# Modulated two-stage transformer with attention, gated mixing and feed-forward layers

A Trainium2 kernel in raw Bass, and a series of changes to it. Each change is traced through the code, then its result is given.

The kernel streams weight slots, in the order of `plan`, through the `raw` ring. ACT and DVE split each one into a high half in `WH` and a low half in `WL`, and PE forms each weight product in `groups` and `wide` from three matmuls per k tile, into one of six rotating PSUM banks. `Program` keeps one instruction list and one counting semaphore per engine; each counted operation returns a token, and later operations wait on the tokens of what they read or overwrite. `take` hands out a bank with its last reader's token, and `t_use` guards each weight buffer. Each `slot` call also runs one `ada_step`, which accumulates a modulation vector on DVE in `aacc` and reduces it on PE. Scoped buffers are reused between phases after `P.barrier()`.

## The inputs

The reference program's inputs, by name, type and shape:

~~~text
x: float32 [1, 512, 1024]
c: float32 [1, 1024]
ada_w: float32 [2, 1024, 9216]
ada_b: float32 [2, 9216]
norm_g: float32 [2, 3, 1024]
ffn_w_in: float32 [2, 2, 1024, 5632]
ffn_w_out: float32 [2, 2, 2816, 1024]
mix_w_in: float32 [2, 1024, 4376]
cmp_pe: float32 [2, 2, 32, 64]
cmp_w1: float32 [2, 2, 32, 64, 128]
cmp_w2: float32 [2, 2, 128, 64]
gm_ln_g: float32 [2, 512]
gm_ln_b: float32 [2, 512]
gm_ws: float32 [2, 8, 128, 128]
gm_bs: float32 [2, 8, 128]
proj_a: float32 [2, 512, 1024]
proj_b: float32 [2, 512, 1024]
w_out: float32 [2, 1024, 1024]
final_g: float32 [1024]
c_2: float32 [1, 1024]
ctx_2: float32 [1, 256, 1024]
c_ctx_2: float32 [1024]
w_ada_2: float32 [2, 1024, 6144]
b_ada_2: float32 [2, 6144]
g_mix_pre_2: float32 [2, 1024]
g_mix_post_2: float32 [2, 1024]
g_mlp_pre_2: float32 [2, 1024]
g_mlp_post_2: float32 [2, 1024]
w_pool_2: float32 [1, 4, 256, 256]
pool_scale_2: float32 [1, 1024]
w_qkv_2: float32 [1, 1024, 1536]
g_q_2: float32 [1, 128]
g_k_2: float32 [1, 128]
w_o_2: float32 [1, 1024, 1024]
w_mlp_in_2: float32 [2, 1024, 4096]
w_mlp_out_2: float32 [2, 4096, 1024]
~~~

## The kernel

This version passes the check below. Parts that the changes do not touch are left out, as marked.

~~~python
from contextlib import ExitStack
import numpy as np
import concourse.bass as bass
from concourse import mybir
F32 = mybir.dt.float32
F32R = mybir.dt.float32r
BF16 = mybir.dt.bfloat16
ALU = mybir.AluOpType
ACT = mybir.ActivationFunctionType
AX = mybir.AxisListType.X
D = 1024
KT = 8
S = 512
C = 256
NF = 22
NF2 = 32
EPS = 1e-6
ENGINES = ("pe", "act", "dve", "pool", "sp")
def ffn_chunks(nf):
    out, at = [], 0
    while at < nf:
        out.append((at, min(4, nf - at)))
        at += 4
    return out
def plan():
    out = []
    def cols(a, idx, r0, nk, c0, n, w):
        for c in range(c0, c0 + n, w):
            out.append((a, idx, r0, nk, c, min(w, c0 + n - c)))
    def ffn1(l, j):
        cs = ffn_chunks(NF)
        for i, (f0, nf) in enumerate(cs):
            for p in range(0, nf, 2):
                out.append(("ffn_w_in", (l, j), 0, KT, (f0 + p) * 128, 256))
                out.append(("ffn_w_in", (l, j), 0, KT, (NF + f0 + p) * 128, 256))
            for g0, ng in ([cs[i - 1]] if i else []) + ([(f0, nf)] if i == len(cs) - 1 else []):
                cols("ffn_w_out", (l, j), g0 * 128, ng, 0, D, 2048 // ng)
    def ffn2(l):
        cs = ffn_chunks(NF2)
        for i, (f0, nf) in enumerate(cs):
            cols("w_mlp_in_2", (l,), 0, KT, f0 * 128, nf * 128, 256)
            for g0, ng in ([cs[i - 1]] if i else []) + ([(f0, nf)] if i == len(cs) - 1 else []):
                cols("w_mlp_out_2", (l,), g0 * 128, ng, 0, D, 2048 // ng)
    for l in range(2):
        ffn1(l, 0)
        cols("mix_w_in", (l,), 0, KT, 512, 768, 256)
        cols("mix_w_in", (l,), 0, KT, 0, 512, 256)
        out.append(("mix_w_in", (l,), 0, KT, 1280, 24))
        out.append(("cmp_w1", (l, 0), 0, 16, 0, 128))
        out.append(("cmp_w1", (l, 1), 0, 16, 0, 128))
        cols("mix_w_in", (l,), 0, KT, 1304, 1024, 256)
        for m in range(4):
            out.append(("mix_w_in", (l,), 0, KT, 2328 + 256 * m, 256))
            out.append(("proj_a", (l,), 0, 4, 256 * m, 256))
            out.append(("mix_w_in", (l,), 0, KT, 3352 + 256 * m, 256))
            out.append(("proj_b", (l,), 0, 4, 256 * m, 256))
        cols("w_out", (l,), 0, KT, 0, D, 256)
        ffn1(l, 1)
    out.append(("w_pool_2", (0,), 0, 8, 0, 256))
    ffn2(0)
    out.append(("w_pool_2", (0,), 0, 8, 0, 256))
    ffn2(0)
    cols("w_qkv_2", (0,), 0, KT, 1024, 512, 256)
    cols("w_qkv_2", (0,), 0, KT, 0, 1536, 256)
    cols("w_o_2", (0,), 0, KT, 0, D, 256)
    ffn2(1)
    return out
def ada_plan():
    out = [(1, l, m, True, False) for l in range(2) for m in range(9)]
    out += [(2, 0, m, True, True) for m in range(6)]
    out += [(2, 1, m, True, m < 2) for m in range(6)]
    return out
VEC = {}
def vec_layout():
    at, out = 0, {}
    for name, n in (("norm_g", 48), ("ada_b", 144), ("final_g", 8), ("b_ada_2", 96), ("g_mix_pre_2", 16),
                    ("g_mix_post_2", 16), ("g_mlp_pre_2", 16), ("g_mlp_post_2", 16), ("pool_scale_2", 8),
                    ("g_q_2", 1), ("g_k_2", 1), ("c", 8), ("c_2", 8), ("c_ctx_2", 8)):
        out[name] = at
        at += n
    return out, at
class Program:
    def __init__(self, nc, ctx):
        self.nc, self.ctx = nc, ctx
        self.queue = {e: [] for e in ENGINES}
        self.count = {e: 0 for e in ENGINES}
        self.sem = {e: ctx.enter_context(nc.semaphore("s_" + e)) for e in ENGINES}
        self.seen = {e: {} for e in ENGINES}
        self.dma_sems = {}
        self.n = 0
    def wait(self, e, *tokens):
        for t in tokens:
            if t is None:
                continue
            if isinstance(t, list):
                self.wait(e, *t)
                continue
            key, sem, val = t
            if self.seen[e].get(key, 0) < val:
                self.seen[e][key] = val
                self.queue[e].append(lambda g, sem=sem, val=val: g.wait_ge(sem, val))
    def op(self, e, fn, *tokens):
        self.wait(e, *tokens)
        self.count[e] += 1
        self.queue[e].append(lambda g, fn=fn, s=self.sem[e]: fn(g).then_inc(s, 1))
        return (e, self.sem[e], self.count[e])
    def quiet(self, e, fn, *tokens):
        self.wait(e, *tokens)
        self.queue[e].append(fn)
    def last(self, e):
        return (e, self.sem[e], self.count[e]) if self.count[e] else None
    def dma(self, e, name, out, in_, *tokens):
        self.wait(e, *tokens)
        if name not in self.dma_sems:
            self.dma_sems[name] = [self.ctx.enter_context(self.nc.semaphore("d_" + name)), 0]
        d = self.dma_sems[name]
        d[1] += 16
        self.queue[e].append(lambda g, s=d[0]: g.dma_start(out, in_).then_inc(s, 16))
        return ("d_" + name, d[0], d[1])
    def everyone(self):
        return [self.last(e) for e in ("pe", "act", "dve", "pool")]
    def barrier(self):
        now = self.everyone()
        for e in ENGINES:
            self.wait(e, now)
    def emit(self, block):
        def run(e):
            def body(g):
                for f in self.queue[e]:
                    f(g)
            return body
        block.tensor(run("pe"))
        block.scalar(run("act"))
        block.vector(run("dve"))
        block.gpsimd(run("pool"))
        block.sync(run("sp"))
def build(nc, A, out):
    ctx = ExitStack()
    P = Program(nc, ctx)
    slots = plan()
    adas = ada_plan()
    VEC, NV = vec_layout()
    names = [0]
    def sb(scope, name, shape, dt=F32):
        names[0] += 1
        return scope.enter_context(nc.sbuf_tensor(f"{name}_{names[0]}", shape, dt))
    with ctx:
        h = sb(ctx, "h", [128, KT, S])
        nH = sb(ctx, "nH", [128, KT, S], F32R)
        nL = sb(ctx, "nL", [128, KT, S], F32R)
        NR, NW, NA = 3, 3, 2
        raw = [sb(ctx, f"raw{i}", [128, 2048]) for i in range(NR)]
        WH = [sb(ctx, f"WH{i}", [128, 2048], F32R) for i in range(NW)]
        WL = [sb(ctx, f"WL{i}", [128, 2048], F32R) for i in range(NW)]
        araw = [sb(ctx, f"araw{i}", [128, 1024]) for i in range(NA)]
        aacc = [sb(ctx, f"aacc{i}", [128, 1024]) for i in range(2)]
        vec = sb(ctx, "vec", [128, NV])
        cs = sb(ctx, "cs", [128, 24])
        mods = sb(ctx, "mods", [128, 38 * 8])
        der = sb(ctx, "der", [128, 2, 32])
        ident = sb(ctx, "ident", [128, 128])
        ones = sb(ctx, "ones", [128, 128])
        epsc = sb(ctx, "epsc", [128, 1])
        tiny = sb(ctx, "tiny", [128, 64])
        banks = [ctx.enter_context(nc.psum_tensor(f"ps{i}", [128, 512], F32)) for i in range(8)]
        class Banks(dict):
            def __init__(self):
                super().__init__({b: None for b in range(8)})
                self.order = list(range(6))
            def __setitem__(self, b, token):
                super().__setitem__(b, token)
                if b < 6:
                    if b in self.order:
                        self.order.remove(b)
                    self.order.append(b)
        bank_free = Banks()
        def take():
            b = bank_free.order.pop(0)
            return b, bank_free[b]
        def mm(out_, lhsT, rhs, start, stop, *tokens, inc=False, **kw):
            f = lambda g: g.matmul(out_, lhsT, rhs, start=start, stop=stop, **kw)
            if inc:
                return P.op("pe", f, *tokens)
            P.quiet("pe", f, *tokens)
        def tr(out_, in_, idn, *tokens, inc=False):
            f = lambda g: g.transpose(out_, in_, idn)
            if inc:
                return P.op("pe", f, *tokens)
            P.quiet("pe", f, *tokens)
        def act(out_, in_, func, *tokens, **kw):
            return P.op("act", lambda g: g.activation(out_, in_, func, **kw), *tokens)
        def tt(out_, a, b, op, *tokens, e="dve"):
            return P.op(e, lambda g: g.tensor_tensor(out_, a, b, op), *tokens)
        def ts(out_, a, s1, s2, op0, op1, *tokens, e="dve"):
            if s2 is None:
                return P.op(e, lambda g: g.tensor_scalar(out_, a, s1, None, op0), *tokens)
            return P.op(e, lambda g: g.tensor_scalar(out_, a, s1, s2, op0, op1), *tokens)
        def stt(out_, a, s, b, op0, op1, *tokens):
            return P.op("dve", lambda g: g.scalar_tensor_tensor(out=out_, in0=a, scalar=s, in1=b, op0=op0, op1=op1),
                        *tokens)
        def cp(e, out_, in_, *tokens):
            if e == "act":
                return act(out_, in_, ACT.Copy, *tokens)
            return P.op(e, lambda g: g.tensor_copy(out_, in_), *tokens)
# ... lines 205 to 212 left out
        def V(name, i=0, n=8):
            return vec[:, VEC[name] + i:VEC[name] + i + n]
# ... lines 215 to 218 left out
        W = A["wst"]
# ... lines 220 to 222 left out
        t_lo = [None] * len(slots)
        t_use = [None] * len(slots)
        def load(k):
            n = slots[k][3] * slots[k][5]
            src = W[offs[k]:offs[k] + 128 * n].rearrange("(p n) -> p n", p=128)
            free = [t_hi[k - NR], t_lo[k - NR]] if k >= NR else None
            t_raw[k] = P.dma("sp", f"raw{k % NR}", raw[k % NR][:, 0:n], src, free)
        def split(k):
            n = slots[k][3] * slots[k][5]
            free = t_use[k - NW] if k >= NW else None
            r, a, b = raw[k % NR], WH[k % NW], WL[k % NW]
            t_hi[k] = act(a[:, 0:n], r[:, 0:n], ACT.Copy, t_raw[k], free)
            t_lo[k] = tt(b[:, 0:n], r[:, 0:n], a[:, 0:n].bitcast(F32), ALU.subtract, t_raw[k], free, t_hi[k])
        def advance():
            done_ = next((i for i in range(st["used"] + 1) if i == st["used"] or t_use[i] is None))
            while st["split"] < min(done_ + NW, len(slots)):
                while st["loaded"] < min(st["split"] + NR, len(slots)):
                    if st["loaded"] >= NR and t_lo[st["loaded"] - NR] is None:
                        break
                    load(st["loaded"])
                    st["loaded"] += 1
                split(st["split"])
                st["split"] += 1
            while st["loaded"] < min(st["split"] + NR, len(slots)):
                load(st["loaded"])
                st["loaded"] += 1
        def slot(want):
            k = st["used"]
            assert slots[k][0] == want, (slots[k], want)
            advance()
            st["used"] += 1
            ada_step()
            _, _, _, nk, _, nc_ = slots[k]
            hi = WH[k % NW][:, 0:nk * nc_].rearrange("p (k c) -> p k c", k=nk)
            lo = WL[k % NW][:, 0:nk * nc_].rearrange("p (k c) -> p k c", k=nk)
            return k, hi, lo, [t_hi[k], t_lo[k]]
        def done(k, tok):
            t_use[k] = tok
        mod_col, c_ = {}, 0
        for b_, l_, m_, a1, a2 in adas:
            mod_col[(b_, l_, m_, 0)] = c_
            c_ += 8
            if a2:
                mod_col[(b_, l_, m_, 1)] = c_
                c_ += 8
        assert c_ <= 38 * 8
        ad = dict(step=0, loaded=0, pend=[])
        t_araw, t_aread, t_acc = {}, {}, [None, None]
        t_red = [None, None]
        acc_i = [0]
        t_mod = {}
        cur = {}
        def ada_load(j):
            t_araw[j] = P.dma("sp", f"araw{j % NA}", araw[j % NA][:, :], A["ast"][j], t_aread.get(j - NA))
        def ada_flush():
            for b, psb, t_pe, m, bias in ad["pend"]:
                t = tt(mods[:, m:m + 8], banks[b][:, 0:8], bias, ALU.add, t_pe)
                bank_free[b] = t
                t_mod[m] = t
            ad["pend"] = []
        def ada_step():
            j = ad["step"]
            if j >= 8 * len(adas):
                ada_flush()
                return
            while ad["loaded"] < min(8 * len(adas), j + NA):
                ada_load(ad["loaded"])
                ad["loaded"] += 1
            b_, l_, m_, a1, a2 = adas[j // 8]
            kt = j % 8
            if kt == 1:
                ada_flush()
            w = araw[j % NA]
            kinds = [0, 1] if a2 else [0]
            for q in kinds:
                if kt == 0:
                    cur[q] = acc_i[0]
                    acc_i[0] = (acc_i[0] + 1) % 2
                a = cur[q]
                col = (0 if b_ == 1 else 8 + 8 * q) + kt
                if kt == 0:
                    t = ts(aacc[a][:, :], w[:, :], cs[:, col:col + 1], None, ALU.mult, None, t_araw[j], t_red[a])
                else:
                    t = stt(aacc[a][:, :], w[:, :], cs[:, col:col + 1], aacc[a][:, :], ALU.mult, ALU.add,
                            t_araw[j], t_acc[a])
                t_acc[a] = t
            t_aread[j] = t
            ad["step"] += 1
            if kt == 7:
                for q in kinds:
                    a = cur[q]
                    b, free = take()
                    for f in range(8):
                        t_pe = mm(banks[b][:, f:f + 1], aacc[a][:, f * 128:f * 128 + 128], ones[:, 0:1], True, True,
                                  free, t_acc[a], inc=(f == 7))
                    t_red[a] = t_pe
                    bias = V("ada_b", l_ * 72 + m_ * 8) if b_ == 1 else V("b_ada_2", l_ * 48 + m_ * 8)
                    ad["pend"].append((b, None, t_pe, mod_col[(b_, l_, m_, q)], bias))
        def mod(b_, l_, m_, q=0):
            m = mod_col[(b_, l_, m_, q)]
            while m not in t_mod:
                if any(p[3] == m for p in ad["pend"]):
                    ada_flush()
                else:
                    ada_step()
            return mods[:, m:m + 8], t_mod[m]
        der_i = [0]
        der_read = [None, None]
        def scaled_gain(g, b_, l_, m_, q=0):
            sh, t1 = mod(b_, l_, m_, q)
            sc, t2 = mod(b_, l_, m_ + 1, q)
            i = der_i[0]
            der_i[0] = 1 - i
            G = der[:, i, 0:8]
            t = stt(G, sc, 1.0, g, ALU.add, ALU.mult, t1, t2, P.last("act"), P.last("dve"), P.last("pool"))
            return G, sh, [t, t1]
        def rstd(scope, tiles, toks, N, dim, pre="n"):
            sq = [sb(scope, f"sq{i}", [128, N]) for i in range(2)]
            ssum = sb(scope, "ssum", [128, N])
# ... lines 342 to 367 left out
            return b, t
        def halves(dH, dL, y, tok, free=None):
            t1 = act(dH, y, ACT.Copy, tok, free)
            t2 = tt(dL, y, dH.bitcast(F32), ALU.subtract, tok, t1, free)
            return [t1, t2]
        def normed(tiles, toks, N, G, Sh, t_gs, keep=None):
            outs = []
            with ExitStack() as sc:
                P.barrier()
                b, t_r = rstd(sc, tiles, toks, N, D)
                t_ = [sb(sc, f"t{i}", [128, N]) for i in range(2)]
                y_ = [sb(sc, f"y{i}", [128, N]) for i in range(2)]
                ty = [None] * len(tiles)
                tl = [None] * len(tiles)
                th = [None] * len(tiles)
                for i, x in enumerate(tiles):
                    t, y = t_[i % 2], y_[i % 2]
                    fr = [ty[i - 2], th[i - 2]] if i >= 2 else None
                    t1 = tt(t[:, :], x, banks[b][:, 0:N], ALU.mult, t_r, toks[i], fr)
                    if i == len(tiles) - 1:
                        bank_free[b] = t1
                    sh = Sh[:, i:i + 1] if Sh is not None else None
                    if keep is not None:
                        if sh is None:
                            ty[i] = th[i] = ts(keep(i), t[:, :], G[:, i:i + 1], None, ALU.mult, None, t1, t_gs)
                        else:
                            ty[i] = th[i] = act(keep(i), t[:, :], ACT.Identity, t1, t_gs, scale=G[:, i:i + 1], bias=sh)
                        outs.append(ty[i])
                        continue
                    th[i] = act(nH[:, i, 0:N], t[:, :], ACT.Identity, t1, t_gs, scale=G[:, i:i + 1], bias=sh)
                    ty[i] = ts(y[:, :], t[:, :], G[:, i:i + 1], sh, ALU.mult, ALU.add, t1, t_gs,
                               tl[i - 2] if i >= 2 else None, e="pool")
                    tl[i] = tt(nL[:, i, 0:N], y[:, :], nH[:, i, 0:N].bitcast(F32), ALU.subtract, ty[i], th[i])
                    outs.append([th[i], tl[i]])
            return outs
        def groups(k, hi, lo, tw, xH, xL, tx, N, each=None):
            nk = hi.shape[1]
            res = []
            for c in range(hi.shape[2] // 128):
                b, free = take()
                cc = slice(c * 128, c * 128 + 128)
                for i in range(nk):
                    for n, (w, x) in enumerate(((hi, xH), (hi, xL), (lo, xH))):
                        t = mm(banks[b][:, 0:N], w[:, i, cc], x(i), i == 0 and n == 0, i == nk - 1 and n == 2,
                               free, tw, tx[i], inc=(i == nk - 1 and n == 2))
                res.append((b, t))
                if c == hi.shape[2] // 128 - 1:
                    done(k, t)
                if each:
                    each(c, b, t)
            return res
        def wide(sl, xH, xL, tx, N):
            cols, res = [], []
            for (k, hi, lo, tw) in sl:
                for c in range(hi.shape[2] // 128):
                    b, free = take()
                    cols.append((b, free, k, hi, lo, tw, slice(c * 128, c * 128 + 128)))
            nk = sl[0][1].shape[1]
            toks = {}
            for i in range(nk):
                for b, free, k, hi, lo, tw, cc in cols:
                    for n, (w, x) in enumerate(((hi, xH), (hi, xL), (lo, xH))):
                        t = mm(banks[b][:, 0:N], w[:, i, cc], x(i), i == 0 and n == 0, i == nk - 1 and n == 2,
                               free, tw, tx[i], inc=(i == nk - 1 and n == 2), skip_group_check=True)
                    toks[b] = t
            for b, free, k, *_ in cols:
                res.append((b, toks[b]))
                done(k, toks[b])
            return res
        nHk = lambda N: (lambda i: nH[:, i, 0:N])
        nLk = lambda N: (lambda i: nL[:, i, 0:N])
        def ffn(nf, w_in, w_out, tx, N, gated, sink):
            with ExitStack() as sc:
                P.barrier()
                hH = sb(sc, "hH", [128, 2, 4, N], F32R)
                hL = sb(sc, "hL", [128, 2, 4, N], F32R)
                a_ = [sb(sc, f"a{i}", [128, N]) for i in range(2)]
                y_ = [sb(sc, f"hy{i}", [128, N]) for i in range(2)]
                chunks = ffn_chunks(nf)
                t_hid = {}
                t_out = {}
                rd = [None, None]
                ra = [None, None]
                n_ = [0]
                def hidden(ci):
                    f0, cn = chunks[ci]
                    for p in range(0, cn, 2):
                        sl = [slot(w_in)]
                        if gated:
                            sl.append(slot(w_in))
                        if ci == 0 and p == 0:
                            res = wide(sl, nHk(N), nLk(N), tx, N)
                        else:
                            res = []
                            for q in sl:
                                res += groups(*q, nHk(N), nLk(N), tx, N)
                        for i in range(2):
                            f = p + i
                            b, t = res[i]
                            u = n_[0] % 2
                            n_[0] += 1
                            a, y = a_[u], y_[u]
                            free_h = t_out.get(ci - 2)
                            if gated:
                                ta = act(a[:, :], banks[b][:, 0:N], ACT.Silu, t, ra[u])
                                bank_free[b] = ta
                                b2, t2 = res[2 + i]
                                ty = tt(y[:, :], a[:, :], banks[b2][:, 0:N], ALU.mult, ta, t2, rd[u])
                                bank_free[b2] = ty
                            else:
                                ta = act(a[:, :], banks[b][:, 0:N], ACT.Relu, t, ra[u])
                                bank_free[b] = ta
                                ty = tt(y[:, :], a[:, :], a[:, :], ALU.mult, ta, rd[u])
                            ra[u] = ty
                            r = halves(hH[:, ci % 2, f, :], hL[:, ci % 2, f, :], y[:, :], ty, free_h)
                            rd[u] = r
                            t_hid[(ci, f)] = r
                def outp(ci):
                    f0, cn = chunks[ci]
                    tx_ = [t_hid[(ci, f)] for f in range(cn)]
                    o = 0
                    while o < 8:
                        q = slot(w_out)
                        def each(c, b, t):
                            bank_free[b] = sink(ci == 0, o + c, b, t)
                        res = groups(*q, lambda i: hH[:, ci % 2, i, :], lambda i: hL[:, ci % 2, i, :], tx_, N, each)
                        o += len(res)
                    t_out[ci] = res[-1][1]
                for ci in range(len(chunks)):
                    hidden(ci)
                    if ci:
                        outp(ci - 1)
                outp(len(chunks) - 1)
        th = [t_h] * 8
        htiles = [h[:, i, :] for i in range(8)]
        def add_to_h(gate, t_g):
            def sink(first, o, b, t):
                th[o] = stt(h[:, o, :], banks[b][:, :], gate[:, o:o + 1], h[:, o, :], ALU.mult, ALU.add, t, t_g, th[o])
                return th[o]
            return sink
        def ffn_block1(l, j):
            G, Sh, tg = scaled_gain(V("norm_g", (l * 3 + 2 * j) * 8), 1, l, 6 * j)
            tx = normed(htiles, th, S, G, Sh, tg)
            g, t_g = mod(1, l, 6 * j + 2)
            gh = der[:, j, 16:24]
            t_g = ts(gh, g, 0.5, None, ALU.mult, None, t_g, P.last("dve"))
            ffn(NF, "ffn_w_in", "ffn_w_out", tx, S, True, add_to_h(gh, t_g))
        def rope(b, t, N, cosT, sinT, dst, tmp, rot, t_tab, frees):
            for q in range(4):
                d0, s0 = 32 * q, 32 * (q ^ 1)
                tr_ = act(rot[d0:d0 + 32, 0:N], banks[b][s0:s0 + 32, 0:N], ACT.Copy, t, frees)
            t1 = tt(tmp[:, 0:N], banks[b][:, 0:N], cosT, ALU.mult, t, t_tab, frees, tr_)
            bank_free[b] = t1
            t2 = tt(rot[:, 0:N], rot[:, 0:N], sinT, ALU.mult, tr_, t_tab)
            return tt(dst, tmp[:, 0:N], rot[:, 0:N], ALU.add, t1, t2)
        def mixer(l):
            G, Sh, tg = scaled_gain(V("norm_g", (l * 3 + 1) * 8), 1, l, 3)
            tx = normed(htiles, th, S, G, Sh, tg)
            mg, t_mg = mod(1, l, 5)
            ph = ExitStack()
            P.barrier()
            yaH = sb(ph, "yaH", [128, 4, S], F32R)
            yaL = sb(ph, "yaL", [128, 4, S], F32R)
            t_ya = attention1(l, tx, yaH, yaL)
            P.barrier()
            ybH = sb(ph, "ybH", [128, 4, S], F32R)
            ybL = sb(ph, "ybL", [128, 4, S], F32R)
            t_yb = gmlp(l, tx, ybH, ybL)
            with ExitStack() as sc:
                P.barrier()
                mH = sb(sc, "mH", [128, 8, S], F32R)
                mL = sb(sc, "mL", [128, 8, S], F32R)
                sg = [sb(sc, "sg", [128, S])] * 2
                t_m = [None] * 8
                mt = [sb(sc, f"mt{i}", [128, S]) for i in range(2)]
                sg_free = [None]
                mt_free = [None, None]
                for m in range(4):
                    prod = {}
                    for which, (nm, xH, xL, ty) in enumerate((("proj_a", yaH, yaL, t_ya), ("proj_b", ybH, ybL, t_yb))):
                        q = slot("mix_w_in")
                        zs = groups(*q, nHk(S), nLk(S), tx, S)
                        ps_ = groups(*slot(nm), lambda i, x=xH: x[:, i, :], lambda i, x=xL: x[:, i, :], ty, S)
                        for i in range(2):
                            f = 2 * m + i
                            b, t = zs[i]
                            g = sg[i]
                            ta = act(g[:, :], banks[b][:, :], ACT.Sigmoid, t, sg_free[0])
                            bank_free[b] = ta
                            b2, t2 = ps_[i]
                            if which == 0:
                                tp = tt(mt[i][:, :], g[:, :], banks[b2][:, :], ALU.mult, ta, t2, mt_free[i])
                                bank_free[b2] = tp
                                sg_free[0] = tp
                                prod[i] = tp
                            else:
                                tp = tt(g[:, :], g[:, :], banks[b2][:, :], ALU.mult, ta, t2)
                                bank_free[b2] = tp
                                tp = tt(mt[i][:, :], mt[i][:, :], g[:, :], ALU.add, tp, prod[i])
                                sg_free[0] = tp
                                t_m[f] = halves(mH[:, f, :], mL[:, f, :], mt[i][:, :], tp)
                                mt_free[i] = t_m[f]
                sink = add_to_h(mg, t_mg)
                for o in range(0, 8, 2):
                    q = slot("w_out")
                    for i, (b, t) in enumerate(groups(*q, lambda i: mH[:, i, :], lambda i: mL[:, i, :], t_m, S)):
                        bank_free[b] = sink(False, o + i, b, t)
            ph.close()
        def attention1(l, tx, yaH, yaL):
            ph = ExitStack()
            q = sb(ph, "q", [128, 4, S])
            ko = [sb(ph, f"ko{i}", [128, S]) for i in range(2)]
            ks = [sb(ph, f"ks{i}", [128, S]) for i in range(2)]
            Vt = [sb(ph, f"Vt{i}", [128, 4, 128]) for i in range(2)]
            kc = sb(ph, "kc", [128, 2, 32])
            vc = sb(ph, "vc", [32, 128])
            gate = sb(ph, "gate", [128, 4, 24])
            negm = sb(ph, "negm", [128, 128], BF16)
            idb = sb(ph, "idb", [128, 128], BF16)
# ... lines 587 to 592 left out
            with ExitStack() as sc:
# ... lines 594 to 598 left out
                R = sb(sc, "R", [128, 16, 62])
                RH = sb(sc, "RH", [128, 16, 62], F32R)
                RL = sb(sc, "RL", [128, 16, 62], F32R)
# ... lines 602 to 699 left out
            PT = [sb(ph, f"PT{i}", [128, S]) for i in range(2)]
# ... lines 701 to 710 left out
            U = len(units)
# ... lines 712 to 719 left out
            def score(u):
# ... lines 721 to 724 left out
                if br == 0:
                    for x in range(4):
                        mm(banks[b][:, 32 * x:32 * x + 32], q[ps_, hh // 2, 128 * x:128 * x + 128], kc[ps_, g, :],
                           x == 0, False, free, wait_c, skip_group_check=True)
                    t = mm(banks[b][:, 0:128], idb[:, :], cneg[:, :], False, True, skip_group_check=True, inc=True)
                    i = ntok["c"] % 2
# ... lines 731 to 746 left out
                K = (ko if hf == g else ks)[br - 1]
                mm(banks[b][:, 0:nk], q[ps_, hh // 2, 128 * qt:128 * qt + 128], K[ps_, 0:nk], True, False,
                   free, wait_c, skip_group_check=True)
                t = mm(banks[b][:, nk - 128:nk], idb[:, :], negm[:, :], False, True, skip_group_check=True, inc=True)
                i = ntok["i"] % 4
# ... lines 752 to 818 left out
        def gmlp(l, tx, ybH, ybL):
            with ExitStack() as sc:
# ... lines 821 to 830 left out
                t_bs = P.dma("sp", "bsb", bsb[:, :, :], A["bsb"][l])
                t_ln = P.dma("sp", "lnp", lnp[:, :, :], A["lnp"][l])
                t_w = tt(wT[:, :, :], wT[:, :, :], msk[:, :].unsqueeze(1).broadcast_to([128, 8, 128]), ALU.mult,
                         t_w, t_ms, e="pool")
                t_u = [None] * 4
                t_v = [None] * 4
                for m in range(4):
                    for i, (b, t) in enumerate(groups(*slot("mix_w_in"), nHk(S), nLk(S), tx, S)):
                        f = 2 * m + i
                        d = uu[:, f, :] if f < 4 else vf[:, f - 4, :]
                        t = act(d, banks[b][:, :], ACT.Gelu_apprx_tanh, t)
                        bank_free[b] = t
                        if f < 4:
                            t_u[f] = t
                        else:
                            t_v[f - 4] = t
                t_n = [None] * 4
                for tt_ in range(4):
                    b, free = take()
                    for f in range(4):
                        t = tr(banks[b][:, f * 128:f * 128 + 128], vf[:, f, tt_ * 128:tt_ * 128 + 128], ident[:, :],
                               free, t_v[f], inc=(f == 3))
                    s = stt_[:, tt_, :]
                    t0 = t
                    t = P.op("dve", lambda g, s=s, b=b: g.bn_stats(s[:, 0:6], banks[b][:, :]), t)
                    t = P.op("dve", lambda g, s=s: g.bn_aggr(s[:, 6:8], s[:, 0:6]), t)
                    t = act(s[:, 8:9], s[:, 7:8], ACT.Sqrt, t, bias=epsc[:, 0:1])
                    t = P.op("dve", lambda g, s=s: g.reciprocal(s[:, 9:10], s[:, 8:9]), t)
                    t = ts(vn[:, tt_, :], banks[b][:, :], s[:, 6:7], s[:, 9:10], ALU.subtract, ALU.mult, t)
# ... lines 860 to 889 left out
        ctiles = [xc[:, i, :] for i in range(8)]
        def post(tiles, x, tx_, N, g, gt, t_gt):
            i = der_i[0]
            der_i[0] = 1 - i
            Gp = der[:, i, 8:16]
            t_gp = tt(Gp, g, gt, ALU.mult, t_gt, P.last("dve"), P.last("act"), P.last("pool"))
            ts_ = [t for _, t in tiles]
            with ExitStack() as sc:
                P.barrier()
                b, t_r = rstd(sc, [a for a, _ in tiles], ts_, N, D)
                t_ = [sb(sc, f"pt{i}", [128, N]) for i in range(2)]
                rd = [None, None]
                for i, (m, tm) in enumerate(tiles):
                    t1 = tt(t_[i % 2][:, :], m, banks[b][:, 0:N], ALU.mult, t_r, tm, rd[i % 2])
                    if i == 7:
                        bank_free[b] = t1
                    tx_[i] = stt(x[i], t_[i % 2][:, :], Gp[:, i:i + 1], x[i], ALU.mult, ALU.add, t1, t_gp, tx_[i])
                    rd[i % 2] = tx_[i]
        def mlp2(l, x, tx_, N, q):
            G, Sh, tg = scaled_gain(V("g_mlp_pre_2", l * 8), 2, l, 3, q)
            tx = normed(x, tx_, N, G, Sh, tg)
            gt, t_gt = mod(2, l, 5, q)
            with ExitStack() as sc:
                P.barrier()
                ma = sb(sc, "ma", [128, KT, N])
                tm = [None] * 8
                def sink(first, o, b, t):
                    if first:
                        tm[o] = cp("dve", ma[:, o, :], banks[b][:, 0:N], t)
                    else:
                        tm[o] = tt(ma[:, o, :], ma[:, o, :], banks[b][:, 0:N], ALU.add, t, tm[o])
                    return tm[o]
                ffn(NF2, "w_mlp_in_2", "w_mlp_out_2", tx, N, False, sink)
                post([(ma[:, o, :], tm[o]) for o in range(8)], x, tx_, N, V("g_mlp_post_2", l * 8), gt, t_gt)
        def pool_block(x, tx_, N, q, cnt):
            G, Sh, tg = scaled_gain(V("g_mix_pre_2"), 2, 0, 0, q)
            with ExitStack() as sc:
                P.barrier()
                hp = sb(sc, "hp", [128, KT, N + 16])
                t_z = P.op("dve", lambda g: g.memset(hp[:, :, 0:8], 0.0))
                t_z = P.op("dve", lambda g: g.memset(hp[:, :, N + 8:N + 16], 0.0))
                tn = normed(x, tx_, N, G, Sh, tg, keep=lambda i: hp[:, i, 8:N + 8])
                gt, t_gt = mod(2, 0, 2, q)
                P.barrier()
                cn = sb(sc, "cn", [128, 4, N])
                ym = sb(sc, "ym", [128, KT, N])
                t_cn = P.dma("sp", "cn", cn[:, :, :], cnt, P.everyone())
                s_ = [sb(sc, f"s{i}", [128, N + 16]) for i in range(2)]
                tx = [None] * 8
                prev = None
                for f in range(8):
                    g = f // 2
                    src, t, lo, hi = hp[:, f, :], [tn[f], t_z], 0, N + 16
                    for lev in range(g + 1):
                        a = 1 if lev == 0 else 2 ** (lev - 1)
                        b_ = 0 if lev == 0 else 2 ** (lev - 1)
                        lo, hi = lo + a, hi - b_
                        d = s_[lev % 2]
                        t = tt(d[:, lo:hi], src[:, lo - a:hi - a], src[:, lo + b_:hi + b_], ALU.add, t, prev)
                        src = d
                    o = s_[(g + 1) % 2]
                    t = tt(o[:, 8:N + 8], src[:, 8:N + 8], cn[:, g, :], ALU.mult, t, t_cn)
                    t = tt(ym[:, f, :], o[:, 8:N + 8], hp[:, f, 8:N + 8], ALU.subtract, t)
                    prev = t
                    tx[f] = halves(nH[:, f, 0:N], nL[:, f, 0:N], ym[:, f, :], t)
                k, hi, lo, tw = slot("w_pool_2")
                tm = [None] * 8
                for g in range(4):
                    res = groups(k, hi[:, 2 * g:2 * g + 2, :], lo[:, 2 * g:2 * g + 2, :], tw,
                                 lambda i: nH[:, 2 * g + i, 0:N], lambda i: nL[:, 2 * g + i, 0:N], tx[2 * g:2 * g + 2], N)
                    for i, (b, t) in enumerate(res):
                        f = 2 * g + i
                        tm[f] = act(ym[:, f, :], banks[b][:, 0:N], ACT.Copy, t, tx[f],
                                    scale=vec[:, VEC["pool_scale_2"] + f:VEC["pool_scale_2"] + f + 1])
                        bank_free[b] = tm[f]
                post([(ym[:, f, :], tm[f]) for f in range(8)], x, tx_, N, V("g_mix_post_2"), gt, t_gt)
# ... lines 966 to 969 left out
        T = S + C
        G, Sh, tg = scaled_gain(V("g_mix_pre_2", 8), 2, 1, 0, 1)
        with ExitStack() as ph:
# ... lines 973 to 977 left out
            Q = sb(ph, "Q", [128, 8, S])
# ... lines 979 to 1021 left out
            def values(b, t, N, hd, base):
                tv = cp("act", vT[:, 0:N], banks[b][:, 0:N], t, fr["vT"])
                bank_free[b] = tv
                bt, free = take()
                for j in range(N // 128):
                    t = tr(banks[bt][:, j * 128:j * 128 + 128], vT[:, j * 128:j * 128 + 128], ident[:, :], free, tv,
                           inc=(j == N // 128 - 1))
                fr["vT"] = t
                t = cp("dve", Vtk[:, base:base + N // 128, hd * 128:hd * 128 + 128],
                       banks[bt][:, 0:N].rearrange("p (a b) -> p a b", b=128), t)
                bank_free[bt] = t
                t_V.append(t)
# ... lines 1034 to 1051 left out
            PT = sb(ph, "PTb", [128, 2, T])
            yo = sb(ph, "yo2", [128, 2, S])
            st2 = sb(ph, "st2", [128, 4, 8])
            SC = 128 ** -0.5
# ... lines 1056 to 1113 left out
            U = len(units)
# ... lines 1115 to 1121 left out
            bank_free[6], bank_free[7] = o_free[6], o_free[7]
        gt, t_gt = mod(2, 1, 2)
        with ExitStack() as sc:
            P.barrier()
            ym = sb(sc, "ym1", [128, KT, S])
            tm = [None] * 8
            for m in range(4):
                for i, (b, t) in enumerate(groups(*slot("w_o_2"), nHk(S), nLk(S), t_o, S)):
                    tm[2 * m + i] = cp("act", ym[:, 2 * m + i, :], banks[b][:, :], t)
                    bank_free[b] = tm[2 * m + i]
            post([(ym[:, f, :], tm[f]) for f in range(8)], htiles, th, S, V("g_mix_post_2", 8), gt, t_gt)
        mlp2(1, htiles, th, S, 0)
        b2.close()
        t_end = [P.dma("sp", f"out{i}", out[:, i, :], h[:, i, :], th[i]) for i in range(8)]
        P.wait("sp", t_end)
        assert st["used"] == len(slots), (st, len(slots))
        block = ctx.enter_context(nc.Block())
        P.emit(block)
# ... lines 1140 to 1146 left out
    def rope(pos):
        ang = (pos.astype(f)[None, :] * inv[p % 32][:, None]).astype(f)
        return np.cos(ang).astype(f), (np.sin(ang).astype(f) * sign).astype(f)
# ... lines 1150 to 1178 left out
_IN = {"ident": (128, 128), "rope1": (128, 4, S), "crope": (128, 2, 32), "rope2": (128, 2, S), "msk": (128, 128),
       "rowok": (128, 4), "cnt": (128, 4, S), "cntc": (128, 4, C)}
def kernel(**inputs):
# ... lines 1182 to 1185 left out
    I = {k: np.asarray(v) for k, v in inputs.items()}
# ... lines 1187 to 1193 left out
    def fm(a):
        r, n = a.shape
        return np.ascontiguousarray(a.T.reshape(n // 128, 128, r).transpose(1, 0, 2))
# ... lines 1197 to 1225 left out
    A = {}
    for n, a in arrays.items():
        A[n] = nc.dram_tensor(f"in_{n}", a.shape, _mybir.dt.from_np(a.dtype), kind="ExternalInput").ap()
    out = nc.dram_tensor("out_0", (128, 8, S), F32, kind="ExternalOutput").ap()
# ... lines 1230 to 1234 left out
~~~

## The check

Each version is built for the chip and then run in the instruction-level simulator with its race detector on. The run must end, and the outputs must be finite and agree with the reference within bounds. A version can fail by a data race (a PSUM bank conflict among them), a semaphore race, a deadlock, NaN or inf, wrong values, a read of memory that it has not written, or a refusal by the build. The simulator fills memory that was never written with NaN and refuses most reads of bytes that still belong to an earlier tile.

## Change 1, to the kernel above

This one passes the check and is taken as given; a later change starts from it.

~~~diff
--- before.py
+++ after.py
@@ -148,7 +148,7 @@
         h = sb(ctx, "h", [128, KT, S])
         nH = sb(ctx, "nH", [128, KT, S], F32R)
         nL = sb(ctx, "nL", [128, KT, S], F32R)
-        NR, NW, NA = 3, 3, 2
+        NR, NW, NA = 2, 4, 2
         raw = [sb(ctx, f"raw{i}", [128, 2048]) for i in range(NR)]
         WH = [sb(ctx, f"WH{i}", [128, 2048], F32R) for i in range(NW)]
         WL = [sb(ctx, f"WL{i}", [128, 2048], F32R) for i in range(NW)]
@@ -500,18 +500,23 @@
                 outp(len(chunks) - 1)
         th = [t_h] * 8
         htiles = [h[:, i, :] for i in range(8)]
-        def add_to_h(gate, t_g):
+        def add_to_h(gate_of):
+            got = []
             def sink(first, o, b, t):
+                if not got:
+                    got.extend(gate_of())
+                gate, t_g = got
                 th[o] = stt(h[:, o, :], banks[b][:, :], gate[:, o:o + 1], h[:, o, :], ALU.mult, ALU.add, t, t_g, th[o])
                 return th[o]
             return sink
         def ffn_block1(l, j):
             G, Sh, tg = scaled_gain(V("norm_g", (l * 3 + 2 * j) * 8), 1, l, 6 * j)
             tx = normed(htiles, th, S, G, Sh, tg)
-            g, t_g = mod(1, l, 6 * j + 2)
-            gh = der[:, j, 16:24]
-            t_g = ts(gh, g, 0.5, None, ALU.mult, None, t_g, P.last("dve"))
-            ffn(NF, "ffn_w_in", "ffn_w_out", tx, S, True, add_to_h(gh, t_g))
+            def half_gate():
+                g, t_g = mod(1, l, 6 * j + 2)
+                gh = der[:, j, 16:24]
+                return gh, ts(gh, g, 0.5, None, ALU.mult, None, t_g, P.last("dve"))
+            ffn(NF, "ffn_w_in", "ffn_w_out", tx, S, True, add_to_h(half_gate))
         def rope(b, t, N, cosT, sinT, dst, tmp, rot, t_tab, frees):
             for q in range(4):
                 d0, s0 = 32 * q, 32 * (q ^ 1)
@@ -523,7 +528,6 @@
         def mixer(l):
             G, Sh, tg = scaled_gain(V("norm_g", (l * 3 + 1) * 8), 1, l, 3)
             tx = normed(htiles, th, S, G, Sh, tg)
-            mg, t_mg = mod(1, l, 5)
             ph = ExitStack()
             P.barrier()
             yaH = sb(ph, "yaH", [128, 4, S], F32R)
@@ -567,11 +571,12 @@
                                 sg_free[0] = tp
                                 t_m[f] = halves(mH[:, f, :], mL[:, f, :], mt[i][:, :], tp)
                                 mt_free[i] = t_m[f]
-                sink = add_to_h(mg, t_mg)
+                sink = add_to_h(lambda: mod(1, l, 5))
                 for o in range(0, 8, 2):
                     q = slot("w_out")
-                    for i, (b, t) in enumerate(groups(*q, lambda i: mH[:, i, :], lambda i: mL[:, i, :], t_m, S)):
+                    def each(i, b, t):
                         bank_free[b] = sink(False, o + i, b, t)
+                    groups(*q, lambda i: mH[:, i, :], lambda i: mL[:, i, :], t_m, S, each)
             ph.close()
         def attention1(l, tx, yaH, yaL):
             ph = ExitStack()
@@ -834,16 +839,17 @@
                          t_w, t_ms, e="pool")
                 t_u = [None] * 4
                 t_v = [None] * 4
+                def each(i, b, t):
+                    f = 2 * m + i
+                    d = uu[:, f, :] if f < 4 else vf[:, f - 4, :]
+                    t = act(d, banks[b][:, :], ACT.Gelu_apprx_tanh, t)
+                    bank_free[b] = t
+                    if f < 4:
+                        t_u[f] = t
+                    else:
+                        t_v[f - 4] = t
                 for m in range(4):
-                    for i, (b, t) in enumerate(groups(*slot("mix_w_in"), nHk(S), nLk(S), tx, S)):
-                        f = 2 * m + i
-                        d = uu[:, f, :] if f < 4 else vf[:, f - 4, :]
-                        t = act(d, banks[b][:, :], ACT.Gelu_apprx_tanh, t)
-                        bank_free[b] = t
-                        if f < 4:
-                            t_u[f] = t
-                        else:
-                            t_v[f - 4] = t
+                    groups(*slot("mix_w_in"), nHk(S), nLk(S), tx, S, each)
                 t_n = [None] * 4
                 for tt_ in range(4):
                     b, free = take()
@@ -908,7 +914,6 @@
         def mlp2(l, x, tx_, N, q):
             G, Sh, tg = scaled_gain(V("g_mlp_pre_2", l * 8), 2, l, 3, q)
             tx = normed(x, tx_, N, G, Sh, tg)
-            gt, t_gt = mod(2, l, 5, q)
             with ExitStack() as sc:
                 P.barrier()
                 ma = sb(sc, "ma", [128, KT, N])
@@ -920,6 +925,7 @@
                         tm[o] = tt(ma[:, o, :], ma[:, o, :], banks[b][:, 0:N], ALU.add, t, tm[o])
                     return tm[o]
                 ffn(NF2, "w_mlp_in_2", "w_mlp_out_2", tx, N, False, sink)
+                gt, t_gt = mod(2, l, 5, q)
                 post([(ma[:, o, :], tm[o]) for o in range(8)], x, tx_, N, V("g_mlp_post_2", l * 8), gt, t_gt)
         def pool_block(x, tx_, N, q, cnt):
             G, Sh, tg = scaled_gain(V("g_mix_pre_2"), 2, 0, 0, q)
@@ -1126,9 +1132,10 @@
             ym = sb(sc, "ym1", [128, KT, S])
             tm = [None] * 8
             for m in range(4):
-                for i, (b, t) in enumerate(groups(*slot("w_o_2"), nHk(S), nLk(S), t_o, S)):
+                def each(i, b, t):
                     tm[2 * m + i] = cp("act", ym[:, 2 * m + i, :], banks[b][:, :], t)
                     bank_free[b] = tm[2 * m + i]
+                groups(*slot("w_o_2"), nHk(S), nLk(S), t_o, S, each)
             post([(ym[:, f, :], tm[f]) for f in range(8)], htiles, th, S, V("g_mix_post_2", 8), gt, t_gt)
         mlp2(1, htiles, th, S, 0)
         b2.close()
~~~

## Change 2, on top of change 1

~~~diff
--- before.py
+++ after.py
@@ -451,37 +451,36 @@
                 n_ = [0]
                 def hidden(ci):
                     f0, cn = chunks[ci]
+                    free_h = t_out.get(ci - 2)
                     for p in range(0, cn, 2):
-                        sl = [slot(w_in)]
-                        if gated:
-                            sl.append(slot(w_in))
+                        ta, us = {}, {}
+                        def first(i, b, t):
+                            u = us[i] = n_[0] % 2
+                            n_[0] += 1
+                            ta[i] = act(a_[u][:, :], banks[b][:, 0:N], ACT.Silu if gated else ACT.Relu, t, ra[u])
+                            bank_free[b] = ta[i]
+                            if not gated:
+                                finish(i, tt(y_[u][:, :], a_[u][:, :], a_[u][:, :], ALU.mult, ta[i], rd[u]))
+                        def second(i, b, t):
+                            u = us[i]
+                            ty = tt(y_[u][:, :], a_[u][:, :], banks[b][:, 0:N], ALU.mult, ta[i], t, rd[u])
+                            bank_free[b] = ty
+                            finish(i, ty)
+                        def finish(i, ty):
+                            u = us[i]
+                            ra[u] = ty
+                            rd[u] = halves(hH[:, ci % 2, p + i, :], hL[:, ci % 2, p + i, :], y_[u][:, :], ty, free_h)
+                            t_hid[(ci, p + i)] = rd[u]
                         if ci == 0 and p == 0:
-                            res = wide(sl, nHk(N), nLk(N), tx, N)
+                            res = wide([slot(w_in) for _ in range(2 if gated else 1)], nHk(N), nLk(N), tx, N)
+                            for i in range(2):
+                                first(i, *res[i])
+                            for i in range(2 if gated else 0):
+                                second(i, *res[2 + i])
                         else:
-                            res = []
-                            for q in sl:
-                                res += groups(*q, nHk(N), nLk(N), tx, N)
-                        for i in range(2):
-                            f = p + i
-                            b, t = res[i]
-                            u = n_[0] % 2
-                            n_[0] += 1
-                            a, y = a_[u], y_[u]
-                            free_h = t_out.get(ci - 2)
+                            groups(*slot(w_in), nHk(N), nLk(N), tx, N, first)
                             if gated:
-                                ta = act(a[:, :], banks[b][:, 0:N], ACT.Silu, t, ra[u])
-                                bank_free[b] = ta
-                                b2, t2 = res[2 + i]
-                                ty = tt(y[:, :], a[:, :], banks[b2][:, 0:N], ALU.mult, ta, t2, rd[u])
-                                bank_free[b2] = ty
-                            else:
-                                ta = act(a[:, :], banks[b][:, 0:N], ACT.Relu, t, ra[u])
-                                bank_free[b] = ta
-                                ty = tt(y[:, :], a[:, :], a[:, :], ALU.mult, ta, rd[u])
-                            ra[u] = ty
-                            r = halves(hH[:, ci % 2, f, :], hL[:, ci % 2, f, :], y[:, :], ty, free_h)
-                            rd[u] = r
-                            t_hid[(ci, f)] = r
+                                groups(*slot(w_in), nHk(N), nLk(N), tx, N, second)
                 def outp(ci):
                     f0, cn = chunks[ci]
                     tx_ = [t_hid[(ci, f)] for f in range(cn)]
~~~

The change restructures `hidden` so that, outside the first `wide` pass, each activation and product is issued from a callback as soon as its matmul group is traced. Two things are to be checked: whether `ra[u]` and `rd[u]` cover the last readers of `a_[u]` and `y_[u]` before each is rewritten, and whether `free_h` covers the last matmuls reading the `hH` and `hL` half being overwritten.

`n_[0]` grows by two per `p`, so tile i of a pair always uses u = i. `a_[u]` is last read by the `tt` in `second`, or by the one in `first` when not gated. `finish` stores that token in `ra[u]` before the next `p` calls `first`, whose activation waits on it. `y_[u]` is read by the ACT copy and the DVE subtract of `halves`; both tokens form the list in `rd[u]`, and both writers of `y_[u]` pass it. Each buffer is rewritten after all its readers.

`hidden(ci)` writes half `ci % 2`, last read by `outp(ci - 2)`. The loop traces that call before `hidden(ci)`, so `free_h` at the top already finds its token. The token belongs to the final matmul of the last tile; the Trainium skill's TensorE page states that matmuls complete in program order, so all earlier reads are covered. `halves` passes it to both writers. Chunks 0 and 1 write fresh halves behind `P.barrier()`.

Callbacks return each bank before the next `take`; `wide` holds four, and `ad["pend"]` two, of six.

Verdict: it passes the check.

Result: the version passed the check.

## Change 3, to the kernel above

~~~diff
--- before.py
+++ after.py
@@ -163,19 +163,11 @@
         epsc = sb(ctx, "epsc", [128, 1])
         tiny = sb(ctx, "tiny", [128, 64])
         banks = [ctx.enter_context(nc.psum_tensor(f"ps{i}", [128, 512], F32)) for i in range(8)]
-        class Banks(dict):
-            def __init__(self):
-                super().__init__({b: None for b in range(8)})
-                self.order = list(range(6))
-            def __setitem__(self, b, token):
-                super().__setitem__(b, token)
-                if b < 6:
-                    if b in self.order:
-                        self.order.remove(b)
-                    self.order.append(b)
-        bank_free = Banks()
+        bank_free = [None] * 8
+        bank_next = [0]
         def take():
-            b = bank_free.order.pop(0)
+            b = bank_next[0]
+            bank_next[0] = (b + 1) % 6
             return b, bank_free[b]
         def mm(out_, lhsT, rhs, start, stop, *tokens, inc=False, **kw):
             f = lambda g: g.matmul(out_, lhsT, rhs, start=start, stop=stop, **kw)
@@ -400,10 +392,11 @@
                     tl[i] = tt(nL[:, i, 0:N], y[:, :], nH[:, i, 0:N].bitcast(F32), ALU.subtract, ty[i], th[i])
                     outs.append([th[i], tl[i]])
             return outs
-        def groups(k, hi, lo, tw, xH, xL, tx, N, each=None):
+        def groups(k, hi, lo, tw, xH, xL, tx, N, tiles=None, kouter=False):
             nk = hi.shape[1]
+            cols = tiles if tiles is not None else range(hi.shape[2] // 128)
             res = []
-            for c in range(hi.shape[2] // 128):
+            for c in cols:
                 b, free = take()
                 cc = slice(c * 128, c * 128 + 128)
                 for i in range(nk):
@@ -411,10 +404,7 @@
                         t = mm(banks[b][:, 0:N], w[:, i, cc], x(i), i == 0 and n == 0, i == nk - 1 and n == 2,
                                free, tw, tx[i], inc=(i == nk - 1 and n == 2))
                 res.append((b, t))
-                if c == hi.shape[2] // 128 - 1:
-                    done(k, t)
-                if each:
-                    each(c, b, t)
+            done(k, res[-1][1])
             return res
         def wide(sl, xH, xL, tx, N):
             cols, res = [], []
@@ -488,10 +478,10 @@
                     o = 0
                     while o < 8:
                         q = slot(w_out)
-                        def each(c, b, t):
-                            bank_free[b] = sink(ci == 0, o + c, b, t)
-                        res = groups(*q, lambda i: hH[:, ci % 2, i, :], lambda i: hL[:, ci % 2, i, :], tx_, N, each)
-                        o += len(res)
+                        res = groups(*q, lambda i: hH[:, ci % 2, i, :], lambda i: hL[:, ci % 2, i, :], tx_, N)
+                        for b, t in res:
+                            bank_free[b] = sink(ci == 0, o, b, t)
+                            o += 1
                     t_out[ci] = res[-1][1]
                 for ci in range(len(chunks)):
                     hidden(ci)
~~~

The change replaces the release-ordered `Banks` with a fixed rotation over six banks and moves the `w_out` drains in `outp` to after `groups` returns. Two things are to be checked: whether each slot's `t_use` token covers every matmul reading its `WH` and `WL`, and whether every bank that `take` hands out carries the token of its latest result's reader, for the widest `w_out` slot too.

`done(k, res[-1][1])` records the increment of the last matmul of the last column tile. The Trainium skill's TensorE page states that matmuls complete in program order, so this covers every read of the slot. `advance` keeps its `done_` bound, so `split(k)` always finds `t_use[k - NW]` set. The weight rings hold.

NF = 22 gives chunks 4, 4, 4, 4, 4, 2. For the last, `plan` makes one `ffn_w_out` slot of 2048 // 2 = 1024 columns, eight tiles in one `groups` call. `take` rotates over six banks, so tile 6 receives tile 0's bank. The `sink` calls come only after `groups` returns, so `bank_free` still holds an older result's token. PE starts tile 6 with no wait on the DVE `stt` that drains tile 0, and the two engines meet in one bank.

A second fault: the modulation bank taken in slot 7 is reached again six takes later, in slot 8, before slot 9's `ada_flush`. DVE reads it after slot 8's drains, in order, so it gives only wrong values, seen in the final comparison; the race ends the run first.

Verdict: it fails with a data race.

Result: the version failed with a data race.

~~~text
PsumBankConflict: PSUM bank conflict (core 0): PE WRITE(ps3) and the earlier DVE READ(ps3) both use PSUM bank 3, partitions 0-31, and nothing orders them: the earlier instruction is DVE instruction #215 and engine PE is only synchronized with DVE instructions through #212. Two engines may not access one 2048-byte PSUM bank within the same 32-partition quadrant at the same time, reads included and whether or not their bytes overlap (here partitions 0-127 on DVE and 0-127 on PE): the bank is one single-ported RAM per partition and the hardware does not arbitrate. On trn2 the NEFF runs to completion and NRT reports TRAINIUM_NC_ERROR_TYPE_PSUM_COLLISION (NRT_EXEC_COMPLETED_WITH_ERR, code 1004), a colliding read can return corrupted data and a colliding Activation or DVE write is mostly dropped; measured for every pairing of a PE write, an Activation read or write and a DVE read or write in one block, clean across quadrants and across banks. Order the two with a semaphore wait, or put them on different banks. (neuron-cc's scheduler fences such pairs, in a pass concourse does not run; Tile serializes the accesses to each PSUM bank.)
[cut]
~~~

## Change 4, on top of change 2

~~~diff
--- before.py
+++ after.py
@@ -266,7 +266,7 @@
                 mod_col[(b_, l_, m_, 1)] = c_
                 c_ += 8
         assert c_ <= 38 * 8
-        ad = dict(step=0, loaded=0, pend=[])
+        ad = dict(step=0, loaded=0, red=[], pend=[])
         t_araw, t_aread, t_acc = {}, {}, [None, None]
         t_red = [None, None]
         acc_i = [0]
@@ -283,14 +283,18 @@
         def ada_step():
             j = ad["step"]
             if j >= 8 * len(adas):
-                ada_flush()
+                if not ad["red"]:
+                    ada_flush()
+                ada_reduce()
                 return
             while ad["loaded"] < min(8 * len(adas), j + NA):
                 ada_load(ad["loaded"])
                 ad["loaded"] += 1
             b_, l_, m_, a1, a2 = adas[j // 8]
             kt = j % 8
-            if kt == 1:
+            if kt == (0 if len(ad["red"]) > 1 or a2 else 1):
+                ada_reduce()
+            if kt == 3:
                 ada_flush()
             w = araw[j % NA]
             kinds = [0, 1] if a2 else [0]
@@ -309,15 +313,17 @@
             t_aread[j] = t
             ad["step"] += 1
             if kt == 7:
-                for q in kinds:
-                    a = cur[q]
-                    b, free = take()
-                    for f in range(8):
-                        t_pe = mm(banks[b][:, f:f + 1], aacc[a][:, f * 128:f * 128 + 128], ones[:, 0:1], True, True,
-                                  free, t_acc[a], inc=(f == 7))
-                    t_red[a] = t_pe
-                    bias = V("ada_b", l_ * 72 + m_ * 8) if b_ == 1 else V("b_ada_2", l_ * 48 + m_ * 8)
-                    ad["pend"].append((b, None, t_pe, mod_col[(b_, l_, m_, q)], bias))
+                ad["red"] = [(cur[q], b_, l_, m_, q) for q in kinds]
+        def ada_reduce():
+            for a, b_, l_, m_, q in ad["red"]:
+                b, free = take()
+                for f in range(8):
+                    t_pe = mm(banks[b][:, f:f + 1], aacc[a][:, f * 128:f * 128 + 128], ones[:, 0:1], True, True,
+                              free, t_acc[a], inc=(f == 7))
+                t_red[a] = t_pe
+                bias = V("ada_b", l_ * 72 + m_ * 8) if b_ == 1 else V("b_ada_2", l_ * 48 + m_ * 8)
+                ad["pend"].append((b, None, t_pe, mod_col[(b_, l_, m_, q)], bias))
+            ad["red"] = []
         def mod(b_, l_, m_, q=0):
             m = mod_col[(b_, l_, m_, q)]
             while m not in t_mod:
~~~

The change moves the modulation reduction matmuls from the last accumulation step into `ada_reduce`, called at a later step, and moves the flush to `kt == 3`. Two things are to be checked: whether each `aacc` buffer keeps its finished sum until `ada_reduce` has read it, and whether `bank_free.order` never runs empty in `take` while `ad["pend"]` holds its banks until the later flush.

`aacc` has two buffers, and `acc_i` alternates them. After a modulation with one kind, the next with one kind starts in the other buffer at `kt == 0`, so the finished sum is untouched when `ada_reduce` reads it at `kt == 1`. If the finished one has two kinds, `len(ad["red"]) > 1` moves the reduction to `kt == 0`. If the next one has two kinds, `a2` does the same. Entry 17 finishes in buffer 1 and entry 18 writes both, so this case occurs. The call stands before the `ts` of the same step, which then waits on the fresh `t_red[a]`; the matmuls wait on `t_acc[a]`, still the last accumulation. Each sum survives until it is read.

A reduction takes one or two banks at `kt` 0 or 1, or after the final step, and `ada_flush` returns them by `kt` 3, or on the following call, before the next reduction, so `ad["pend"]` stays at two or fewer. `wide` holds four tiles and so does the `zs` and `ps_` pair in `mixer`: six with the pending two, and `Banks` has six. The callbacks in `outp` hold one. `mod` keeps stepping until `red` has become `pend` and is flushed.

Verdict: it passes the check.

Result: the version passed the check.
